# A change to a kernel

A Trainium2 kernel in Tile for eight cores. Each change is traced through the code before it is run; then its result is given, and at the end why.

## The inputs

From the reference program:

~~~python
D_MODEL = 1024
BATCH = 1
SEQ = 1024
DEPTH = 1
CHUNK = 64
N_META = 16
SWA_HEADS = 8
SWA_KV_HEADS = 2
SWA_HEAD_DIM = 64
SWA_WINDOW = 128
SWA_WIN_CHUNKS = SWA_WINDOW // CHUNK
MLA_HEADS = 4
MLA_NOPE = 128
MLA_ROPE = 64
MLA_V = 128
MLA_Q_LORA = 256
MLA_KV_LORA = 128
MLA_Q_BLOCK = 128
ROPE_BASE = 10000.0
REL_BUCKETS = 32
REL_MAX_DIST = 128
D_FF = 2816
EPS = 1e-6
NEG_INF = -1e30
SWA_Q_W = SWA_HEADS * SWA_HEAD_DIM
SWA_KV_W = SWA_KV_HEADS * SWA_HEAD_DIM
D_IN = SWA_Q_W + 2 * SWA_KV_W + MLA_Q_LORA + MLA_KV_LORA + MLA_ROPE
D_MIX_OUT = SWA_Q_W + MLA_HEADS * MLA_V
kernel_name = "hymba_swa_sink_mla_macaron"
_drawn_inputs = setup_float32
def setup_float32(seed: int = 0) -> dict:
    key = jax.random.key(0)
    ks = jax.random.split(key, 22)
    def nrm(k, shape, scale):
        return jax.random.normal(k, shape, jnp.float32) * scale
    def gain(k, shape):
        return 1.0 + 0.1 * jax.random.normal(k, shape, jnp.float32)
    return {
        "x": nrm(ks[0], (BATCH, SEQ, D_MODEL), 1.0),
        "meta_tokens": nrm(ks[1], (N_META, D_MODEL), 1.0),
        "g_ffn1": gain(ks[2], (DEPTH, D_MODEL)),
        "w1_gate": nrm(ks[3], (DEPTH, D_MODEL, D_FF), D_MODEL ** -0.5),
        "w1_up": nrm(ks[4], (DEPTH, D_MODEL, D_FF), D_MODEL ** -0.5),
        "w1_down": nrm(ks[5], (DEPTH, D_FF, D_MODEL), D_FF ** -0.5),
        "g_mix": gain(ks[6], (DEPTH, D_MODEL)),
        "w_in": nrm(ks[7], (DEPTH, D_MODEL, D_IN), D_MODEL ** -0.5),
        "sinks": nrm(ks[8], (DEPTH, SWA_HEADS), 1.0),
        "rel_bias": nrm(ks[9], (REL_BUCKETS, SWA_HEADS), 0.5),
        "g_q_lora": gain(ks[10], (DEPTH, MLA_Q_LORA)),
        "w_uq": nrm(ks[11], (DEPTH, MLA_Q_LORA, MLA_HEADS, MLA_NOPE + MLA_ROPE), MLA_Q_LORA ** -0.5),
        "g_kv_lora": gain(ks[12], (DEPTH, MLA_KV_LORA)),
        "w_uk": nrm(ks[13], (DEPTH, MLA_KV_LORA, MLA_HEADS, MLA_NOPE), MLA_KV_LORA ** -0.5),
        "w_uv": nrm(ks[14], (DEPTH, MLA_KV_LORA, MLA_HEADS, MLA_V), MLA_KV_LORA ** -0.5),
        "w_o": nrm(ks[15], (DEPTH, D_MIX_OUT, D_MODEL), D_MIX_OUT ** -0.5),
        "g_ffn2": gain(ks[16], (DEPTH, D_MODEL)),
        "w2_gate": nrm(ks[17], (DEPTH, D_MODEL, D_FF), D_MODEL ** -0.5),
        "w2_up": nrm(ks[18], (DEPTH, D_MODEL, D_FF), D_MODEL ** -0.5),
        "w2_down": nrm(ks[19], (DEPTH, D_FF, D_MODEL), D_FF ** -0.5),
        "g_final": gain(ks[20], (D_MODEL,)),
    }
def setup_float32(seed=0):
    import zlib
    import numpy as np
    out = dict(_drawn_inputs(seed))
    spreads = {}
    factors = {'sinks': 41.743, 'g_q_lora': 6.547, 'g_kv_lora': 4.594, 'rel_bias': 4.46, 'g_ffn2': 4.307}
    for name, (base, spread) in spreads.items():
        noise = np.random.default_rng([zlib.crc32(name.encode()), seed]).standard_normal(out[name].shape)
        drawn = base * np.exp(spread * noise) if base else spread * noise
        out[name] = __import__('jax').numpy.asarray(drawn.astype(out[name].dtype))
    for name, factor in factors.items():
        out[name] = (out[name] * factor).astype(out[name].dtype)
    return out
def setup_inputs():
    return {k: jnp.asarray(v).astype(jnp.bfloat16) for k, v in setup_float32(0).items()}
~~~

## The kernel

This version passes the check below. Parts that the changes do not touch are left out, as marked.

~~~python
import math
import ml_dtypes
import numpy as np
import concourse.bass as bass
import concourse.tile as tile
from concourse import mybir
from concourse.libnrt import PhysicalAddress, get_dma_mask_from_physical, logical_to_physical_core_id
BF = mybir.dt.bfloat16
F32 = mybir.dt.float32
F16 = mybir.dt.float16
ALU = mybir.AluOpType
ACTF = mybir.ActivationFunctionType
AX = mybir.AxisListType
NPBF = ml_dtypes.bfloat16
EPS = 1e-6
NEG = -1e30
PAIR = ("core_a", "core_b")
NK = 1040
NB = 208
UW = 464
BIG = 60000.0
def input_shard_spec():
    return {
        "x": (None, PAIR, None),
        "meta_tokens": (PAIR, None),
        "w1_gate": (None, None, "hbm"),
        "w1_up": (None, None, "hbm"),
        "w1_down": (None, "hbm", None),
        "w2_gate": (None, None, "hbm"),
        "w2_up": (None, None, "hbm"),
        "w2_down": (None, "hbm", None),
    }
def _bucket(rel):
    n = np.abs(rel)
    large = np.searchsorted(np.array([8, 12, 16, 23, 32, 46, 64, 91]), n, side="right") + 7
    return np.where(rel > 0, 16, 0) + np.where(n < 8, n, large)
def _tables():
    inv = (np.float32(10000.0) ** (-np.arange(0, 64, 2, dtype=np.float32) / np.float32(64))).astype(np.float32)
    cs = np.zeros((8, 128, 130), np.float32)
    onehot = np.zeros((8, 32, UW), np.float32)
    bmask = np.zeros((8, 128, NB), np.float32)
    kmask = np.zeros((8, 2, NK), np.float32)
    for c in range(8):
# ... lines 44 to 62 left out
def kernel(tc: tile.TileContext, ins: dict, outs: list) -> None:
# ... lines 64 to 70 left out
    d_id = nc.inline_tensor(np.eye(128).astype(NPBF), name="t_id")
    d_rev = nc.inline_tensor(np.eye(128)[::-1].copy().astype(NPBF), name="t_rev")
    ind = np.zeros((2, 512), np.float32)
    ind[0] = (np.arange(512) % 128 < 64)
    ind[1] = 1 - ind[0]
    d_fold = nc.inline_tensor(np.tile(np.eye(64), (2, 2)).astype(np.float16), name="t_fold")
    d_ind = nc.inline_tensor((BIG * ind).astype(np.float16), name="t_ind")
    ORDERED = {mybir.EngineType.PE, mybir.EngineType.DVE, mybir.EngineType.Activation}
    sync_dep = mybir.DependencyInfo(mybir.DependencyClass.Sync, mybir.DependencyReason.DATA)
    def after(dma, gate):
        tc.add_manual_dep(dma.ins, gate.ins.name, sync_dep, reason="load order")
    with (
        tc.sbuf_pool(name="sb", bufs=1) as sb,
        tc.sbuf_pool(name="wk", bufs=2) as wk,
    ):
        def T(name, shape, dt=BF, tag=None):
            return sb.tile(shape, dt, name=name, tag=tag or name)
        ld = nc.sync.dma_start
        x2, mt = ins["x"][0], ins["meta_tokens"]
        xA, xB = T("xA", [128, 1024]), T("xB", [128, 1024])
        ident = T("ident", [128, 128])
        xm = T("xm", [4, 1024])
        g1b = T("g1b", [128, 8])
        tc.keep_in_program_order(nc.scalar.preload_act_table_set("natural_log_exp_and_others"))
        ld(xA[:], x2[0:128, :])
        ld(ident[:], d_id[:, :])
        ld(xB[:], x2[128:256, :])
        nc.gpsimd.dma_start(g1b[:], ins["g_ffn1"][0].rearrange("(p k) -> p k", k=8))
        nc.gpsimd.dma_start(xm[:], mt[:, :])
        vpid = nc.vector.partition_id()
        vhalf = vpid % 2
        pid = nc.sync.partition_id()
        half = pid % 2
        GCH = [(0, 1), (1, 1), (2, 3), (5, 3), (8, 3)]
        DCH = [(0, 3), (3, 4), (7, 4)]
        def load_gu(n, wgate, wup, chunks):
            ts, ds = {}, []
            for i in chunks:
                j0, w = GCH[i]
                for src, nm in ((wgate, "g"), (wup, "u")):
                    t = sb.tile([128, 8, w * 128], BF, name=f"w{n}{nm}{i}", tag=f"w{nm}{i}")
                    pat = "(p k) f -> p k f" if n == 1 else "(k p) f -> p k f"
                    ds.append(ld(t[:], src[0].rearrange(pat, k=8)[:, :, j0 * 128 : (j0 + w) * 128]))
                    ts[nm, i] = t
            return ts, ds
        def load_d(n, wdown):
            d, ds = [], []
            for i, (j0, w) in enumerate(DCH):
                t = sb.tile([128, w, 1024], BF, name=f"w{n}d{i}", tag=f"wd{i}")
                ds.append(ld(t[:], wdown[0, j0 * 128 : (j0 + w) * 128, :].rearrange("(j p) d -> p j d", p=128)))
                d.append(t)
            return d, ds
        def gpick(ts, nm, j):
            for i, (j0, w) in enumerate(GCH):
                if j0 <= j < j0 + w:
                    return ts[nm, i][:, :, (j - j0) * 128 : (j - j0 + 1) * 128]
        def dpick(ts, j):
            for t, (j0, w) in zip(ts, DCH):
                if j0 <= j < j0 + w:
                    return t[:, j - j0, :]
        relb, oh, bm = T("relb", [32, 8]), T("oh", [32, UW]), T("bm", [128, NB])
        gpid = nc.gpsimd.partition_id()
        def per_core(eng, t, d, p):
            eng.dma_start(t, d[:, :, :][bass.ds(p, 1)].rearrange("o p f -> (o p) f"))
        nc.gpsimd.dma_start(relb[:], ins["rel_bias"][:, :])
        per_core(nc.gpsimd, oh[:], d_oh, gpid)
        per_core(nc.gpsimd, bm[:], d_bm, gpid)
        w1, _ = load_gu(1, ins["w1_gate"], ins["w1_up"], range(3))
        w1x, _ = load_gu(1, ins["w1_gate"], ins["w1_up"], [3, 4])
        w1.update(w1x)
        xown = T("xown", [128, 1024])
        ld(xown[:], x2[bass.ds(half * 128, 128), :])
        xmo = T("xmo", [2, 1024])
        ld(xmo[:], mt[bass.ds(half * 2, 2), :])
        w1d, _ = load_d(1, ins["w1_down"])
        cs = T("cs", [128, 130], F32)
        per_core(nc.sync, cs[:], d_cs, pid)
        krx = T("krx", [66, NK], F16)
        per_core(nc.sync, krx[64:66], d_km, pid)
        qx = T("qx", [66, 512], F16)
        ld(qx[64:66], d_ind[:, :])
        fold = T("fold", [128, 128], F16)
        ld(fold[:], d_fold[:, :])
        rev = T("rev", [128, 128])
        ld(rev[:], d_rev[:, :])
        gb = T("gb", [128, 19])
        with nc.allow_non_contiguous_dma("small gains"):
            ld(gb[:, 0:8], ins["g_mix"][0].rearrange("(m p) -> p m", p=128))
            ld(gb[:, 8:16], ins["g_ffn2"][0].rearrange("(m p) -> p m", p=128))
            ld(gb[:, 16:18], ins["g_q_lora"][0].rearrange("(m p) -> p m", p=128))
            ld(gb[:, 18:19], ins["g_kv_lora"][0].rearrange("(m p) -> p m", p=128))
        win = T("win", [128, 8, 1216])
        win_src = ins["w_in"][0].rearrange("(k p) n -> p k n", p=128)
        ld(win[:, :, 512:1216], win_src[:, :, 512:1216])
        wuq = T("wuq", [128, 2, 4, 192])
        wuk = T("wuk", [128, 4, 128])
        snk = T("snk", [128, 8])
        epst = T("epst", [128, 1], F32)
        nc.vector.memset(epst[:], EPS)
        g1 = T("g1", [128, 8], F32)
        identh = T("identh", [128, 128], F16)
        nc.gpsimd.tensor_copy(identh[:], ident[:])
# ... lines 173 to 182 left out
        GROUP = [list(range(8))]
        def pair_send(cc, dst, src, sem):
            for arm in tc.SwitchCoreId([mybir.EngineType.Pool], n=128):
                me = arm.pa.phys
                pa = PhysicalAddress.from_phys(me ^ 1)
                cc.remote_dma(
                    dst, src, remote_sem=sem, pid=pa.pnc, routing_id=pa.rid,
                    dma_engine_mask=get_dma_mask_from_physical(me, me ^ 1),
                )
            cc.wait_inc(sem, 16, acquire=[dst])
        with tc.collective(
            replica_groups=GROUP, shared_outs=[r1[:], ckvT[:], krx[0:64], kvall[:]], sems=4,
        ) as cc:
            s_r1, s_kv, s_kr, s_ck = cc.sems
            psA_cm = tc.psum_pool(name="psA", bufs=7, reuse_waits="tile")
            psA = psA_cm.__enter__()
            def bank(pool, name, shape, dt=F32, tag="b", bufs=None):
                kw = {} if bufs is None else {"bufs": bufs}
                return pool.tile(shape, dt, name=name, tag=tag, **kw)
            def rstd(r, ss, n):
                nc.scalar.activation(r, ss, ACTF.Ln, bias=epst[0 : ss.shape[0]], scale=1.0 / n)
                nc.scalar.activation(r, r, ACTF.Exp, scale=-0.5)
            warm = T("warm", [128, 512], tag="sq1")
            nc.vector.memset(warm[:], 0.0)
            pwm = bank(psA, "pwm", [128, 512], tag="x", bufs=1)
            for _ in range(6):
                nc.tensor.matmul(pwm[:], warm[:, 0:128], warm[:], start=True, stop=True)
            xT = T("xT", [128, 8, 260], tag="hg")
            xnT = T("xnT", [128, 8, 260], F16)
            rsx = T("rsx", [128, 260], F32, tag="qn")
            jA, jV = wk.tile([128, 512], BF, name="jA", tag="jA"), wk.tile([128, 512], BF, name="jV", tag="jV")
            ssx, rx = T("ssx", [128, 2, 3], F32), T("rx", [128, 3], F32)
            dgA, dgB, dgm = T("dgA", [128, 128], F16), T("dgB", [128, 128], F16), T("dgm", [4, 4], F16)
            onesh = T("onesh", [128, 128], F16)
            nc.gpsimd.memset(onesh[:], 1.0)
            split = lambda t: t.rearrange("p k (h c) -> p k h c", h=2)
            row = lambda t: t.rearrange("p (h c) -> p h c", h=2)
            def squares(i, src, n):
                nc.scalar.activation(jA[0:n], src[:, 0:512], ACTF.Square, accum_out=ssx[0:n, 0, i : i + 1])
                nc.vector.scalar_tensor_tensor(jV[0:n], src[:, 512:1024], 1.0, src[:, 512:1024], ALU.mult, ALU.mult, accum_out=ssx[0:n, 1, i : i + 1])
            with tc.manual_schedule(engines=ORDERED):
                nc.vector.memset(ssx[:], 1.0)
                squares(0, xA, 128)
                nc.vector.tensor_copy(g1[:], g1b[:])
                ptx = [bank(psA, "ptx", [128, 2, 2, 128], BF) for _ in range(4)]
                for h, src in ((0, xA), (1, xB)):
                    for k in range(8):
                        nc.tensor.transpose(ptx[k // 2][:, k % 2, h, :], src[:, k::8], ident[:])
                ptm = bank(psA, "ptm", [128, 8, 2, 2], BF)
                for k in range(8):
                    nc.tensor.transpose(ptm[:, k].rearrange("p a b -> p (a b)"), xm[:, k::8], ident[0:4, 0:4])
                gk = g1[:].unsqueeze(2).unsqueeze(3)
                for i in range(4):
                    dst = split(xT[:, 2 * i : 2 * i + 2, :])[:, :, :, 0:128]
                    if i % 2:
                        for k in range(2):
                            nc.scalar.activation(dst[:, k], ptx[i][:, k], ACTF.Copy, scale=g1[:, 2 * i + k : 2 * i + k + 1])
                    else:
                        nc.vector.tensor_tensor(dst, ptx[i][:], gk[:, 2 * i : 2 * i + 2].to_broadcast([128, 2, 2, 128]), ALU.mult)
                        if i == 0:
                            nc.vector.tensor_tensor(split(xT[:])[:, :, :, 128:130], ptm[:], gk.to_broadcast([128, 8, 2, 2]), ALU.mult)
                squares(1, xB, 128)
                squares(2, xm, 4)
                nc.vector.tensor_tensor(rx[:], ssx[:, 0, :], ssx[:, 1, :], ALU.add)
                rstd(rx[:], rx[:], 1024)
                tc.keep_in_program_order(nc.scalar.preload_act_table(ACTF.Silu))
                nc.vector.tensor_scalar(dgA[:], ident[:], rx[:, 0:1], None, ALU.mult)
                nc.vector.tensor_scalar(dgB[:], ident[:], rx[:, 1:2], None, ALU.mult)
                nc.vector.tensor_scalar(dgm[:], ident[0:4, 0:4], rx[0:4, 2:3], None, ALU.mult)
            def normalise_x():
                prs = bank(psA, "prs", [128, 260], tag="x", bufs=1)
                nc.tensor.matmul(prs[:, 0:128], onesh[:], dgA[:], start=True, stop=True)
                nc.tensor.matmul(row(prs)[:, :, 128:130], onesh[0:4, :], dgm[:], start=True, stop=True)
                nc.tensor.matmul(prs[:, 130:258], onesh[:], dgB[:], start=True, stop=True)
                nc.vector.tensor_copy(rsx[:], prs[:])
                nc.gpsimd.tensor_tensor(split(xnT[:])[:, :, :, 128:130], split(xT[:])[:, :, :, 128:130],
                                        row(rsx)[:, :, 128:130].unsqueeze(1).to_broadcast([128, 8, 2, 2]), ALU.mult)
                for k in range(8):
                    nc.vector.scalar_tensor_tensor(row(xnT[:, k, :])[:, :, 0:128], ptx[k // 2][:, k % 2], g1[:, k : k + 1],
                                                   row(rsx)[:, :, 0:128], ALU.mult, ALU.mult)
            bias = T("bias", [128, 8, NB])
            def relative_bias():
                pb = bank(psA, "pb", [8, UW], tag="x", bufs=1)
                nc.tensor.matmul(pb[:], relb[:], oh[:], start=True, stop=True)
                ub = T("ub", [8, UW], tag="qt")
                nc.vector.tensor_copy(ub[:], pb[:])
                ud = tc.dram_tile([8, UW], BF, name="ud")
                nc.gpsimd.dma_start(ud[:, :], ub[:])
                with nc.allow_non_contiguous_dma("toeplitz"):
                    for c0, n, o in ((0, 128, 64), (128, 64, 0), (192, 16, 320)):
                        nc.gpsimd.dma_start(bias[:, :, c0 : c0 + n], bass.AP(ud.tensor, ud.offset + o, [[1, 128], [UW, 8], [1, n]]))
            hT = T("hT", [128, 11, 260])
            def gate_up(w, j, x, name):
                p = bank(psA, name, [128, 260])
                for k in range(8):
                    nc.tensor.matmul(p[:], gpick(w1, w, j)[:, k, :], x[:, k, :], start=k == 0, stop=k == 7)
                return p
            def hidden(j, pg, pu, raw):
                sg = wk.tile([128, 260], F32, name="sg", tag="sg")
                if raw:
                    gs = T("gs1_%d" % j, [128, 2, 260], F32, tag="s1")
                    nc.vector.tensor_tensor(gs[:, 0], pg[:], rsx[:], ALU.mult)
                    nc.vector.tensor_tensor(gs[:, 1], pu[:], rsx[:], ALU.mult)
                    pg, pu = gs[:, 0], gs[:, 1]
                else:
                    pg, pu = pg[:], pu[:]
                nc.scalar.activation(sg[:], pg, ACTF.Silu)
                nc.vector.tensor_tensor(hT[:, j, bass.ds(vhalf * 130, 130)], sg[:, 0:130], pu[:, 0:130], ALU.mult)
                nc.vector.tensor_tensor(hT[:, j, bass.ds(130 - vhalf * 130, 130)], sg[:, 130:260], pu[:, 130:260], ALU.mult)
            with tc.manual_schedule(engines=ORDERED):
                first = [[gate_up(w, 0, xT, "p" + w) for w in "gu"]]
                normalise_x()
                first.append([gate_up(w, 1, xT, "p" + w) for w in "gu"])
                for j in range(2):
                    hidden(j, *first[j], True)
                relative_bias()
                for j in range(2, 11):
                    hidden(j, gate_up("g", j, xnT, "pg"), gate_up("u", j, xnT, "pu"), False)
            tc.keep_in_program_order(nc.scalar.preload_act_table_set("natural_log_exp_and_others"))
            nc.gpsimd.tensor_copy(gf[:], gb[:])
            nc.gpsimd.tensor_scalar(ident2[:], ident[:], 2.0, None, ALU.mult)
            s1 = T("s1", [128, 8, 130])
            for m in range(8):
                pd = bank(psA, "pdp", [128, 130])
                for j in range(11):
                    nc.tensor.matmul(pd[:], dpick(w1d, j)[:, m * 128 : (m + 1) * 128], hT[:, j, 130:260], start=j == 0, stop=j == 10)
                if m % 2:
                    nc.scalar.activation(s1[:, m, :], pd[:], ACTF.Copy, scale=0.5)
                else:
                    nc.vector.tensor_scalar(s1[:, m, :], pd[:], 0.5, None, ALU.mult)
            pair_send(cc, r1[:], s1[:], s_r1)
            nc.gpsimd.tensor_tensor(bias[:], bias[:], bm[:].unsqueeze(1).to_broadcast([128, 8, NB]), ALU.add)
            pt = bank(psA, "ptmo", [128, 8, 2], BF)
            for k in range(8):
                nc.tensor.transpose(pt[:, k, :], xmo[:, k * 128 : (k + 1) * 128], ident[0:2, 0:2])
            xmT = T("xmT", [128, 8, 2], F32)
            nc.vector.tensor_copy(xmT[:], pt[:])
            nc.vector.tensor_tensor(r1[:, :, 128:130], r1[:, :, 128:130], xmT[:], ALU.add)
            n1T, n1L = T("n1T", [128, 8, 130]), T("n1L", [128, 8, 130], tag="xm")
            h1b, sq1 = T("h1b", [128, 8, 130]), T("sq1", [128, 8, 130])
            wkr, wqr = T("wkr", [128, 8, 128]), T("wqr", [128, 2, 4, 128])
            nc.gpsimd.tensor_copy(wkr[:, :, 0:64], win[:, :, 1152:1216])
            nc.gpsimd.tensor_copy(wkr[:, :, 64:96], win[:, :, 1184:1216])
            nc.gpsimd.tensor_copy(wkr[:, :, 96:128], win[:, :, 1152:1184])
            def proj(name, lhs, parts=(n1T,)):
                p = bank(psA, name, [128, 130])
                for i, n in enumerate(parts):
                    for k in range(8):
                        nc.tensor.matmul(p[:], lhs(k), n[:, k, :], start=i + k == 0, stop=k == 7 and i == len(parts) - 1)
                return p
            rs1, css, rkv = T("rs1", [128, 130], F32), T("css", [128, 130], F32), T("rkv", [128, 130], F32)
            kt, cr, csq = T("kt", [128, 130], F16), T("cr", [128, 130], F32), T("csq", [128, 130])
            krs, ckvs, kvs = T("krs", [64, 130], F16), T("ckvs", [128, 130], F16), T("kvs", [128, 2, 66])
            kband, vband = T("kband", [128, NB]), T("vband", [128, NB])
            wukT = T("wukT", [128, 4, 128])
            with tc.manual_schedule(engines=ORDERED):
                hs = []
                def low(m):
                    nc.vector.scalar_tensor_tensor(n1L[:, m, :], hs[m][:], gmix[:, m : m + 1], n1T[:, m, :], ALU.mult, ALU.subtract)
                for m in range(8):
                    pd = bank(psA, "pdo", [128, 130])
                    for j in range(11):
                        nc.tensor.matmul(pd[:], dpick(w1d, j)[:, m * 128 : (m + 1) * 128], hT[:, j, 0:130], start=j == 0, stop=False)
                    nc.tensor.matmul(pd[:, 0:128], xown[:, m * 128 : (m + 1) * 128], ident2[:], start=False, stop=True)
                    h = wk.tile([128, 130], F32, name="h1", tag="h1", bufs=4)
                    hs.append(h)
                    gate = nc.vector.scalar_tensor_tensor(h[:], pd[:], 0.5, r1[:, m, :], ALU.mult, ALU.add)
                    gate1 = gate if m == 0 else gate1
                    nc.scalar.activation(n1T[:, m, :], h[:], ACTF.Copy, scale=gmix[:, m : m + 1])
# ... lines 352 to 355 left out
                low(7)
                pss = bank(psA, "pss", [128, 130])
                for m in range(8):
                    nc.tensor.matmul(pss[:], ones[:], sq1[:, m, :], start=m == 0, stop=m == 7)
                rstd(rs1[:], pss[:], 1024)
                nc.gpsimd.tensor_tensor(css[:], cs[:], rs1[:], ALU.mult)
                pc = proj("pc", lambda k: win[:, k, 1024:1152], (n1T, n1L))
                nc.vector.tensor_tensor(cr[:], pc[:], rs1[:], ALU.mult)
                nc.scalar.activation(csq[:], cr[:], ACTF.Square)
                pkv = [proj("pkv", lambda k: win[:, k, c0 : c0 + 128]) for c0 in (512, 640)]
                pcs = bank(psA, "pcs", [128, 130])
                nc.tensor.matmul(pcs[:], ones[:], csq[:], start=True, stop=True)
                for i in range(2):
                    nc.vector.tensor_tensor(kvs[:, i, :], pkv[i][:, 64:130], rs1[:, 64:130], ALU.mult)
                rstd(rkv[:], pcs[:], 128)
                pk = proj("pk", lambda k: wkr[:, k, :])
                nc.vector.tensor_tensor(kband[:, 0:128], pkv[0][:, 0:128], rs1[:, 0:128], ALU.mult)
                gate2 = nc.vector.scalar_tensor_tensor(ckvs[:], cr[:], gkv, rkv[:], ALU.mult, ALU.mult)
                nc.vector.tensor_tensor(kt[:], pk[:], css[:], ALU.mult)
                pkf = bank(psA, "pkf", [128, 130])
                nc.tensor.matmul(pkf[:], fold[:], kt[:], start=True, stop=True)
                nc.scalar.copy(krs[:], pkf[0:64])
                nc.vector.tensor_tensor(vband[:, 0:128], pkv[1][:, 0:128], rs1[:, 0:128], ALU.mult)
            qld = [ld(wuk[:], ins["w_uk"][0]), ld(wuq[:], ins["w_uq"][0].rearrange("(k p) h e -> p k h e", p=128))]
            for h in range(8):
                c0 = (h % 4) * 128 + (h // 4) * 64
                qld.append(ld(win[:, :, c0 : c0 + 64], win_src[:, :, h * 64 : (h + 1) * 64]))
            sk_ap = ins["sinks"][:, :]
            qld.append(ld(snk[:], bass.AP(sk_ap.tensor, sk_ap.offset, [[0, 128], [1, 8]])))
            for d in qld:
                after(d, gate1)
            pw = bank(psA, "pw", [128, 512], BF)
            for h in range(4):
                nc.tensor.transpose(pw[:, h * 128 : (h + 1) * 128], wuk[:, h, :], ident[:])
            nc.scalar.copy(wukT[:], pw[:].rearrange("p (h n) -> p h n", h=4))
            nc.gpsimd.tensor_copy(wqr[:, :, :, 0:64], wuq[:, :, :, 128:192])
            nc.gpsimd.tensor_copy(wqr[:, :, :, 64:96], wuq[:, :, :, 160:192])
            nc.gpsimd.tensor_copy(wqr[:, :, :, 96:128], wuq[:, :, :, 128:160])
            for dst, src, sem in (
                (kvall[:], kvs[:].rearrange("p a b -> p (a b)"), s_kv),
                (ckvT[:].rearrange("p (r f) -> p r f", r=8), ckvs[:], s_ck),
                (krx[0:64].rearrange("p (r f) -> p r f", r=8), krs[:], s_kr),
            ):
                cc.remote_dma_broadcast_einops(dst, src, remote_sem=sem, repeat="R p f -> S p R f")
            cc.wait_inc(s_kv, 16, acquire=[kvall[:]])
            cc.wait_inc(s_ck, 16, acquire=[ckvT[:]])
            cc.wait_inc(s_kr, 16, acquire=[krx[0:64]])
            wuv = T("wuv", [128, 4, 128])
            w2, w2ds = load_gu(2, ins["w2_gate"], ins["w2_up"], [0, 1])
            w2ds.append(ld(wuv[:], ins["w_uv"][0]))
            wo = T("wo", [128, 8, 1024])
            wo_src = ins["w_o"][0].rearrange("(t p) n -> p t n", p=128)
            w2ds.append(ld(wo[:, 0:4, :], wo_src[:, 0:4, :]))
            w2ds.append(ld(wo[:, 4:8, :], wo_src[:, 4:8, :]))
            w2x, ds = load_gu(2, ins["w2_gate"], ins["w2_up"], [2, 3, 4])
            w2.update(w2x)
            for d in w2ds + ds:
                after(d, gate2)
            psA_cm.__exit__(None, None, None)
        psS_cm = tc.psum_pool(name="psS", bufs=4, reuse_waits="tile")
        psS = psS_cm.__enter__()
        def t_tile(name, shape, dt=F32):
            return bank(psS, name, shape, dt, tag="t")
        def sc_tile(name, shape=[128, 2, 512]):
            return bank(psS, name, shape, F32, tag="sc", bufs=2)
        qa = T("qa", [128, 8, 128])
        nc.gpsimd.memset(qa[:], 0.0)
# ... lines 423 to 429 left out
        cqg, cqs = T("cqg", [128, 2, 128], F16), T("cqs", [128, 2, 128])
        qn, qt, ql = T("qn", [128, 4, 128], F16), T("qt", [128, 4, 128], F16), T("ql", [128, 4, 128], F16)
        rq, csq2 = T("rq", [128, 128], F32), T("csq2", [128, 128], F32)
        ckvR = ckvT[:].rearrange("p (r f) -> p r f", r=8)
# ... lines 434 to 438 left out
        for a in range(2):
            nc.gpsimd.memset(psw[a][:, :, NB:256], 0.0)
        ckv = T("ckv", [128, 9, 128], F16)
        pTs = [T("pTs%d" % a, [128, 4, 2, 128], tag=("sq1", "wkr")[a]) for a in range(2)]
        nmx, nms, sm, ri, mm = (T(n, [128, 4], F32) for n in ("nmx", "nms", "sm", "ri", "mm"))
        msb = T("msb", [128, 4, 16], F32)
        pm, pTm, ols = {}, {}, {}
        def proj2(name, c0, parts):
            p = t_tile(name, [128, 128])
            for i, n in enumerate(parts):
                for k in range(8):
                    nc.tensor.matmul(p[:], win[:, k, c0 : c0 + 128], n[:, k, 0:128], start=i + k == 0, stop=k == 7 and i == len(parts) - 1)
            return p
        def latent_q(t):
            p = proj2("pq", 768 + t * 128, (n1T, n1L))
            cqr = wk.tile([128, 128], F32, name="cqr", tag="h1", bufs=4)
            nc.vector.tensor_tensor(cqr[:], p[:], rs1[:, 0:128], ALU.mult)
            nc.scalar.activation(cqg[:, t, :], cqr[:], ACTF.Copy, scale=gq[:, t : t + 1])
            nc.scalar.activation(cqs[:, t, :], cqr[:], ACTF.Square)
        def swa_q(t):
            p = proj2("pqa", t * 128, (n1T,))
            nc.vector.tensor_tensor(qa[0:64, t, :], p[0:64], rs8[0:64], ALU.mult)
            nc.vector.tensor_tensor(qa[64:128, t + 4, :], p[64:128], rs8[64:128], ALU.mult)
        def q_norm():
            pqs = t_tile("pqs", [128, 128])
            for t in range(2):
                nc.tensor.matmul(pqs[:], ones[:], cqs[:, t, :], start=t == 0, stop=t == 1)
            rstd(rq[:], pqs[:], 256)
            nc.gpsimd.tensor_tensor(csq2[:], cs[:, 0:128], rq[:], ALU.mult)
        def q_nope():
            pn = t_tile("pn", [128, 4, 128])
            for h in range(4):
                for t in range(2):
                    nc.tensor.matmul(pn[:, h, :], wuq[:, t, h, 0:128], cqg[:, t, :], start=t == 0, stop=t == 1)
            nc.scalar.copy(qn[:], pn[:])
        def q_rope():
            pr = t_tile("pr", [128, 4, 128])
            for h in range(4):
                for t in range(2):
                    nc.tensor.matmul(pr[:, h, :], wqr[:, t, h, :], cqg[:, t, :], start=t == 0, stop=t == 1)
            nc.vector.tensor_tensor(qt[:], pr[:], csq2[:].unsqueeze(1).to_broadcast([128, 4, 128]), ALU.mult)
        def q_latent():
            pl = t_tile("pl", [128, 4, 128])
            for h in range(4):
                nc.tensor.matmul(pl[:, h, :], wukT[:, h, :], qn[:, h, :], start=True, stop=True)
            nc.vector.tensor_tensor(ql[:], pl[:], rq[:].unsqueeze(1).to_broadcast([128, 4, 128]), ALU.mult)
        def q_fold():
            pqf = t_tile("pqf", [128, 512])
            nc.tensor.matmul(pqf[:], fold[:], qt[:].rearrange("p h q -> p (h q)"), start=True, stop=True)
            nc.scalar.copy(qx[0:64], pqf[0:64])
        def gathered():
            prev = (vpid + 7) % 8
            pv = kvall[:, bass.ds(prev, 1), :]
            nc.vector.tensor_copy(kband[:, 128:192], pv[:, 0, 0:64])
            nc.vector.tensor_copy(kband[:, 192:208].rearrange("p (r f) -> p r f", f=2), kvall[:, :, 64:66])
            nc.vector.tensor_copy(vx[:, 0:64], pv[:, 0, 66:130])
            nc.vector.tensor_copy(vx[:, 64:80].rearrange("p (r f) -> p r f", f=2), kvall[:, :, 130:132])
            nc.vector.tensor_copy(cm[:, 0:16].rearrange("p (r f) -> p r f", f=2), ckvR[:, :, 128:130])
        swt = {}
        def swa_scores(a):
            sc = sc_tile("sw").rearrange("p a (b c) -> p (a b) c", b=2)
            swt[a] = sc
            for i in range(4):
                nc.tensor.matmul(sc[:, i, 0:NB], rev[:], bias[:, 4 * a + i, :], start=True, stop=False)
                nc.tensor.matmul(sc[:, i, 0:NB], qa[:, 4 * a + i, :], kband[:], start=False, stop=True)
        def swa_exp(a):
            sc, c = swt[a], slice(4 * a, 4 * a + 4)
            nc.vector.tensor_reduce(mx8[:, c], sc[:, :, 0:NB], AX.X, ALU.max)
            nc.vector.tensor_tensor(mx8[:, c], mx8[:, c], snk[:, c], ALU.max)
            nc.vector.tensor_scalar(nm8[:, c], mx8[:, c], -1.0, None, ALU.mult)
            nc.gpsimd.tensor_tensor(es8[:, c], snk[:, c], nm8[:, c], ALU.add)
            for i in range(4):
                h = 4 * a + i
                nc.scalar.activation(psw[a][:, i, 0:NB], sc[:, i, 0:NB], ACTF.Exp, bias=nm8[:, h : h + 1])
            nc.scalar.activation(es8[:, c], es8[:, c], ACTF.Exp)
        def swa_turn(a):
            pt = t_tile("pts", [128, 4, 2, 128], BF)
            for i in range(4):
                for b in range(2):
                    nc.tensor.transpose(pt[:, i, b, :], psw[a][:, i, b * 128 : (b + 1) * 128], ident[:])
            nc.scalar.copy(pTs[a][:], pt[:])
        def swa_values(a):
            pos = t_tile("pos", [128, 4, 65])
            for i in range(4):
                for b in range(2):
                    nc.tensor.matmul(pos[:, i, :], pTs[a][:, i, b, :], vT[:, b, a, :], start=b == 0, stop=b == 1)
            c = slice(4 * a, 4 * a + 4)
            nc.vector.tensor_tensor(sm8[:, c], pos[:, :, 64], es8[:, c], ALU.add)
            nc.vector.reciprocal(ri8[:, c], sm8[:, c])
            nc.vector.tensor_tensor(mixq[:, a * 256 : (a + 1) * 256].rearrange("p (h d) -> p h d", h=4), pos[:, :, 0:64],
                                    ri8[:, c].unsqueeze(2).to_broadcast([128, 4, 64]), ALU.mult)
        def swa_mix():
            pt = t_tile("ptmx", [128, 4, 128], BF)
            for k in range(4):
                nc.tensor.transpose(pt[:, k, :], mixq[:, k * 128 : (k + 1) * 128], ident[:])
            nc.vector.tensor_copy(mix[:, 0:4, :], pt[:])
        def turn_v():
            pt = t_tile("ptv", [128, 2, 128], BF)
            nc.tensor.transpose(pt[:, 0, :], vband[:, 0:128], ident[:])
            nc.tensor.transpose(pt[:, 1, :], vx[:], ident[:])
            nc.scalar.copy(vT[:, :, :, 0:64], pt[:].rearrange("p b (a d) -> p b a d", a=2))
        def turn_ckv():
            pt = t_tile("ptc", [128, 8, 128], F16)
            for i in range(8):
                nc.tensor.transpose(pt[:, i, :], ckvR[:, i, 0:128], identh[:])
            nc.vector.tensor_copy(ckv[:, 0:8, :], pt[:])
            pt = t_tile("ptc9", [128, 128], F16)
            nc.tensor.transpose(pt[:], cm[:], identh[:])
            nc.vector.tensor_copy(ckv[:, 8, :], pt[:])
        def mla_meta():
            pt = t_tile("ptms", [128, 4, 16])
            for h in range(4):
                o = pt[:, h, :].rearrange("p (r f) -> p r f", f=2)
                nc.tensor.matmul(o, ql[:, h, :], ckvR[:, :, 128:130], start=True, stop=False)
                nc.tensor.matmul(o, qx[:, h * 128 : (h + 1) * 128], krR[:, :, 128:130], start=False, stop=True)
            nc.vector.tensor_copy(msb[:], pt[:])
            nc.vector.tensor_reduce(mm[:], msb[:], AX.X, ALU.max)
        def mla_scores(h):
            sc = sc_tile("sc")
            hs = slice(h, h + 1)
            for i in range(2):
                nc.tensor.matmul(sc[:, i].rearrange("p (a b) -> p a b", a=4), ql[:, h, :], ckvR[:, 4 * i : 4 * i + 4, 0:128], start=True, stop=False)
            for i in range(2):
                nc.tensor.matmul(sc[:, i].rearrange("p (a b) -> p a b", a=4), qx[:, h * 128 : (h + 1) * 128], krR[:, 4 * i : 4 * i + 4, 0:128], start=False, stop=True)
            nc.vector.tensor_reduce(nmx[:, hs], sc[:], AX.XY, ALU.max)
            nc.vector.tensor_scalar(nms[:, hs], nmx[:, hs], mm[:, hs], -scale, ALU.max, ALU.mult)
            p = T("p%d" % (h % 2), [128, 1152], F16)
            pm[h] = p
            nc.gpsimd.memset(p[:, NK:1152], 0.0)
            nc.scalar.activation(p[:, 1024:NK], msb[:, h, :], ACTF.Exp, bias=nms[:, hs], scale=scale)
            nc.scalar.activation(p[:, 0:1024].rearrange("p (a b) -> p a b", a=2), sc[:], ACTF.Exp, bias=nms[:, hs], scale=scale, accum_out=sm[:, hs])
        def mla_turn(h):
            p, hs = pm[h], slice(h, h + 1)
            pT = wk.tile([128, 9, 128], F16, name="pT", tag="pT")
# ... lines 573 to 580 left out
            s2m = wk.tile([128, 1], F32, name="s2m", tag="s2m")
            nc.vector.tensor_reduce(s2m[:], p[:, 1024:NK], AX.X, ALU.add)
            nc.vector.tensor_tensor(sm[:, hs], sm[:, hs], s2m[:], ALU.add)
            nc.vector.reciprocal(ri[:, hs], sm[:, hs])
        def mla_values(h):
            po = t_tile("po", [128, 128])
            for i in range(9):
                nc.tensor.matmul(po[:], ckv[:, i, :], pTm[h][:, i, :], start=i == 0, stop=i == 8)
            ols[h] = wk.tile([128, 128], BF, name="ol", tag="ol")
            nc.scalar.copy(ols[h][:], po[:])
        def mla_up(h):
            pu = t_tile("puv", [128, 128])
            nc.tensor.matmul(pu[:], ols[h][:], wuv[:, h, :], start=True, stop=True)
            nc.scalar.activation(mixq[:, 512 + h * 128 : 640 + h * 128], pu[:], ACTF.Copy, scale=ri[:, h : h + 1])
        def mla_mix(h):
            pt = t_tile("ptm2", [128, 128], BF)
            nc.tensor.transpose(pt[:], mixq[:, 512 + h * 128 : 640 + h * 128], ident[:])
            nc.vector.tensor_copy(mix[:, 4 + h, :], pt[:])
        pwo = []
        def wo_add(k, c):
            nc.tensor.matmul(pwo[c][:], mix[:, k, :], wo[:, k, c * 512 : (c + 1) * 512], start=k == 0, stop=k == 7)
        def residual(c):
            for m in range(4):
                nc.tensor.matmul(pwo[c][:, m * 128 : (m + 1) * 128], h1b[:, 4 * c + m, 0:128], ident[:], start=False, stop=False)
        yall = T("yall", [128, 8, 1024], tag="win")
        with tc.manual_schedule(engines=ORDERED):
# ... lines 607 to 621 left out
        with tc.collective(replica_groups=GROUP, shared_outs=[n2r, r2[:], yall[:]], sems=9) as cc:
# ... lines 623 to 674 left out
            for c in range(2):
                j2 = wk.tile([128, 512], BF, name="j2", tag="jA")
# ... lines 677 to 695 left out
            psS_cm.__exit__(None, None, None)
            psB_cm = tc.psum_pool(name="psB", bufs=8, reuse_waits="tile")
            psB = psB_cm.__enter__()
            pair_send(cc, n2r, n2[:, 0], s_n2)
# ... lines 700 to 704 left out
            def gu2(j, who):
# ... lines 706 to 712 left out
                sg = wk.tile([128, 256], F32, name="sg2", tag="sg")
                if who == 0:
                    gs = wk.tile([128, 2, 128], F32, name="gs", tag="gs")
# ... lines 716 to 723 left out
            OWN = 5
# ... lines 725 to 744 left out
            for c in range(2):
# ... lines 746 to 751 left out
                jf = wk.tile([128, 512], BF, name="jf", tag="jV")
# ... lines 753 to 777 left out
~~~

## The check

Each version is built for the chip and then run in the instruction-level simulator with its race detector on. The run must end, and the outputs must be finite and agree with the reference within bounds. A version can fail by a data race, a semaphore race, a deadlock, NaN or inf, wrong values, a read of memory that it has not written, or a refusal by the build. The simulator fills memory that was never written with NaN and refuses most reads of bytes that still belong to an earlier tile. Tile gives a tile its slot at its first write; tiles of one tag take their slots in the order in which the code first writes them, while other ready work may be reordered; a deadlock over slots is found when the kernel is built. The race detector takes semaphore waits and drains, with what follows from them, as order. Queue order serves between TensorE's matmuls and transposes, except in the row-tile case below; on another engine it does not order a compute instruction's write after an earlier compute instruction's read, whatever the distance. It also counts as data races, when nothing orders them, two engines on one PSUM bank and 32-partition quadrant, reads included; two matmuls from different row tiles of one tiling mode into one bank and quadrant; and two Pool instructions in which different Q7 cores both read or both write the same 16 partitions, the cores being counted from each operand's start partition. A wait on an engine's compute instruction covers its earlier compute instructions. Most reads of SBUF or PSUM bytes last written under another tensor's name are refused, padding included.

## Change 1, to the kernel above

~~~diff
--- before.py
+++ after.py
@@ -91,17 +91,20 @@
         ident = T("ident", [128, 128])
         xm = T("xm", [4, 1024])
         g1b = T("g1b", [128, 8])
-        tc.keep_in_program_order(nc.scalar.preload_act_table_set("natural_log_exp_and_others"))
+        for d in (
+            nc.scalar.dma_start(xB[:], x2[128:256, :]),
+            nc.scalar.dma_start(g1b[:], ins["g_ffn1"][0].rearrange("(p k) -> p k", k=8)),
+            nc.scalar.dma_start(xm[:], mt[:, :]),
+            nc.scalar.preload_act_table_set("natural_log_exp_and_others"),
+        ):
+            tc.keep_in_program_order(d)
         ld(xA[:], x2[0:128, :])
         ld(ident[:], d_id[:, :])
-        ld(xB[:], x2[128:256, :])
-        nc.gpsimd.dma_start(g1b[:], ins["g_ffn1"][0].rearrange("(p k) -> p k", k=8))
-        nc.gpsimd.dma_start(xm[:], mt[:, :])
         vpid = nc.vector.partition_id()
         vhalf = vpid % 2
         pid = nc.sync.partition_id()
         half = pid % 2
-        GCH = [(0, 1), (1, 1), (2, 3), (5, 3), (8, 3)]
+        GCH = [(0, 2), (2, 3), (5, 3), (8, 3)]
         DCH = [(0, 3), (3, 4), (7, 4)]
         def load_gu(n, wgate, wup, chunks):
             ts, ds = {}, []
@@ -135,8 +138,8 @@
         nc.gpsimd.dma_start(relb[:], ins["rel_bias"][:, :])
         per_core(nc.gpsimd, oh[:], d_oh, gpid)
         per_core(nc.gpsimd, bm[:], d_bm, gpid)
-        w1, _ = load_gu(1, ins["w1_gate"], ins["w1_up"], range(3))
-        w1x, _ = load_gu(1, ins["w1_gate"], ins["w1_up"], [3, 4])
+        w1, _ = load_gu(1, ins["w1_gate"], ins["w1_up"], range(2))
+        w1x, _ = load_gu(1, ins["w1_gate"], ins["w1_up"], [2, 3])
         w1.update(w1x)
         xown = T("xown", [128, 1024])
         ld(xown[:], x2[bass.ds(half * 128, 128), :])
@@ -220,10 +223,22 @@
             def squares(i, src, n):
                 nc.scalar.activation(jA[0:n], src[:, 0:512], ACTF.Square, accum_out=ssx[0:n, 0, i : i + 1])
                 nc.vector.scalar_tensor_tensor(jV[0:n], src[:, 512:1024], 1.0, src[:, 512:1024], ALU.mult, ALU.mult, accum_out=ssx[0:n, 1, i : i + 1])
+            bias = T("bias", [128, 8, NB])
+            def relative_bias():
+                pb = bank(psA, "pb", [8, UW], tag="x", bufs=1)
+                nc.tensor.matmul(pb[:], relb[:], oh[:], start=True, stop=True)
+                ub = T("ub", [8, UW], tag="qt")
+                nc.scalar.copy(ub[:], pb[:])
+                ud = tc.dram_tile([8, UW], BF, name="ud")
+                nc.gpsimd.dma_start(ud[:, :], ub[:])
+                with nc.allow_non_contiguous_dma("toeplitz"):
+                    for c0, n, o in ((0, 128, 64), (128, 64, 0), (192, 16, 320)):
+                        nc.gpsimd.dma_start(bias[:, :, c0 : c0 + n], bass.AP(ud.tensor, ud.offset + o, [[1, 128], [UW, 8], [1, n]]))
+                nc.gpsimd.tensor_tensor(bias[:], bias[:], bm[:].unsqueeze(1).to_broadcast([128, 8, NB]), ALU.add)
             with tc.manual_schedule(engines=ORDERED):
                 nc.vector.memset(ssx[:], 1.0)
+                nc.vector.tensor_copy(g1[:], g1b[:])
                 squares(0, xA, 128)
-                nc.vector.tensor_copy(g1[:], g1b[:])
                 ptx = [bank(psA, "ptx", [128, 2, 2, 128], BF) for _ in range(4)]
                 for h, src in ((0, xA), (1, xB)):
                     for k in range(8):
@@ -241,6 +256,7 @@
                         nc.vector.tensor_tensor(dst, ptx[i][:], gk[:, 2 * i : 2 * i + 2].to_broadcast([128, 2, 2, 128]), ALU.mult)
                         if i == 0:
                             nc.vector.tensor_tensor(split(xT[:])[:, :, :, 128:130], ptm[:], gk.to_broadcast([128, 8, 2, 2]), ALU.mult)
+                relative_bias()
                 squares(1, xB, 128)
                 squares(2, xm, 4)
                 nc.vector.tensor_tensor(rx[:], ssx[:, 0, :], ssx[:, 1, :], ALU.add)
@@ -260,17 +276,6 @@
                 for k in range(8):
                     nc.vector.scalar_tensor_tensor(row(xnT[:, k, :])[:, :, 0:128], ptx[k // 2][:, k % 2], g1[:, k : k + 1],
                                                    row(rsx)[:, :, 0:128], ALU.mult, ALU.mult)
-            bias = T("bias", [128, 8, NB])
-            def relative_bias():
-                pb = bank(psA, "pb", [8, UW], tag="x", bufs=1)
-                nc.tensor.matmul(pb[:], relb[:], oh[:], start=True, stop=True)
-                ub = T("ub", [8, UW], tag="qt")
-                nc.vector.tensor_copy(ub[:], pb[:])
-                ud = tc.dram_tile([8, UW], BF, name="ud")
-                nc.gpsimd.dma_start(ud[:, :], ub[:])
-                with nc.allow_non_contiguous_dma("toeplitz"):
-                    for c0, n, o in ((0, 128, 64), (128, 64, 0), (192, 16, 320)):
-                        nc.gpsimd.dma_start(bias[:, :, c0 : c0 + n], bass.AP(ud.tensor, ud.offset + o, [[1, 128], [UW, 8], [1, n]]))
             hT = T("hT", [128, 11, 260])
             def gate_up(w, j, x, name):
                 p = bank(psA, name, [128, 260])
@@ -290,13 +295,13 @@
                 nc.vector.tensor_tensor(hT[:, j, bass.ds(vhalf * 130, 130)], sg[:, 0:130], pu[:, 0:130], ALU.mult)
                 nc.vector.tensor_tensor(hT[:, j, bass.ds(130 - vhalf * 130, 130)], sg[:, 130:260], pu[:, 130:260], ALU.mult)
             with tc.manual_schedule(engines=ORDERED):
-                first = [[gate_up(w, 0, xT, "p" + w) for w in "gu"]]
+                pgs = [gate_up("g", j, xT, "pg") for j in range(2)]
                 normalise_x()
-                first.append([gate_up(w, 1, xT, "p" + w) for w in "gu"])
-                for j in range(2):
+                first = [(pgs[j], gate_up("u", j, xT, "pu")) for j in range(2)]
+                first.append([gate_up(w, 2, xT, "p" + w) for w in "gu"])
+                for j in range(3):
                     hidden(j, *first[j], True)
-                relative_bias()
-                for j in range(2, 11):
+                for j in range(3, 11):
                     hidden(j, gate_up("g", j, xnT, "pg"), gate_up("u", j, xnT, "pu"), False)
             tc.keep_in_program_order(nc.scalar.preload_act_table_set("natural_log_exp_and_others"))
             nc.gpsimd.tensor_copy(gf[:], gb[:])
@@ -311,7 +316,6 @@
                 else:
                     nc.vector.tensor_scalar(s1[:, m, :], pd[:], 0.5, None, ALU.mult)
             pair_send(cc, r1[:], s1[:], s_r1)
-            nc.gpsimd.tensor_tensor(bias[:], bias[:], bm[:].unsqueeze(1).to_broadcast([128, 8, NB]), ALU.add)
             pt = bank(psA, "ptmo", [128, 8, 2], BF)
             for k in range(8):
                 nc.tensor.transpose(pt[:, k, :], xmo[:, k * 128 : (k + 1) * 128], ident[0:2, 0:2])
@@ -321,9 +325,6 @@
             n1T, n1L = T("n1T", [128, 8, 130]), T("n1L", [128, 8, 130], tag="xm")
             h1b, sq1 = T("h1b", [128, 8, 130]), T("sq1", [128, 8, 130])
             wkr, wqr = T("wkr", [128, 8, 128]), T("wqr", [128, 2, 4, 128])
-            nc.gpsimd.tensor_copy(wkr[:, :, 0:64], win[:, :, 1152:1216])
-            nc.gpsimd.tensor_copy(wkr[:, :, 64:96], win[:, :, 1184:1216])
-            nc.gpsimd.tensor_copy(wkr[:, :, 96:128], win[:, :, 1152:1184])
             def proj(name, lhs, parts=(n1T,)):
                 p = bank(psA, name, [128, 130])
                 for i, n in enumerate(parts):
@@ -335,7 +336,10 @@
             krs, ckvs, kvs = T("krs", [64, 130], F16), T("ckvs", [128, 130], F16), T("kvs", [128, 2, 66])
             kband, vband = T("kband", [128, NB]), T("vband", [128, NB])
             wukT = T("wukT", [128, 4, 128])
-            with tc.manual_schedule(engines=ORDERED):
+            with tc.manual_schedule(engines=ORDERED | {mybir.EngineType.Pool}):
+                nc.gpsimd.tensor_copy(wkr[:, :, 0:64], win[:, :, 1152:1216])
+                nc.gpsimd.tensor_copy(wkr[:, :, 64:96], win[:, :, 1184:1216])
+                nc.gpsimd.tensor_copy(wkr[:, :, 96:128], win[:, :, 1152:1184])
                 hs = []
                 def low(m):
                     nc.vector.scalar_tensor_tensor(n1L[:, m, :], hs[m][:], gmix[:, m : m + 1], n1T[:, m, :], ALU.mult, ALU.subtract)
@@ -401,13 +405,13 @@
             cc.wait_inc(s_ck, 16, acquire=[ckvT[:]])
             cc.wait_inc(s_kr, 16, acquire=[krx[0:64]])
             wuv = T("wuv", [128, 4, 128])
-            w2, w2ds = load_gu(2, ins["w2_gate"], ins["w2_up"], [0, 1])
+            w2, w2ds = load_gu(2, ins["w2_gate"], ins["w2_up"], [0])
             w2ds.append(ld(wuv[:], ins["w_uv"][0]))
             wo = T("wo", [128, 8, 1024])
             wo_src = ins["w_o"][0].rearrange("(t p) n -> p t n", p=128)
             w2ds.append(ld(wo[:, 0:4, :], wo_src[:, 0:4, :]))
             w2ds.append(ld(wo[:, 4:8, :], wo_src[:, 4:8, :]))
-            w2x, ds = load_gu(2, ins["w2_gate"], ins["w2_up"], [2, 3, 4])
+            w2x, ds = load_gu(2, ins["w2_gate"], ins["w2_up"], [1, 2, 3])
             w2.update(w2x)
             for d in w2ds + ds:
                 after(d, gate2)
~~~

### Trace

**Step 1. The hunks, in order.**
- Hunk 1: `xB`, `g1b` and `xm` load from the ACT queue, held in program order before the table preload. `GCH` goes from five chunks to `[(0, 2), (2, 3), (5, 3), (8, 3)]`, so tags `wg0..3` and `wu0..3` remain.
- Hunk 2: the w1 calls take chunks 0-1, then 2-3.
- Hunk 3: `bias` and `relative_bias` move up. `ub` is copied by ACT rather than DVE, and the `bm` add joins the function. `g1` is copied before `squares(0)`.
- Hunk 4: `relative_bias()` is called after the `xT` evictions and before `squares(1)`.
- Hunks 5, 6: the old definition goes. Gate 0 and gate 1 now precede `normalise_x()`, and j=2 joins the raw path.
- Hunks 7, 8: the old `bm` add and the old `wkr` copies go.
- Hunk 9: the `wkr` copies open a manual block that now also orders Pool.
- Hunk 10: the w2 calls take `[0]`, then `[1, 2, 3]`.

**Step 2. ACT loads.** Does anything read `xB`, `g1b` or `xm` before the load lands? The readers are the `src[:, k::8]` and `xm[:, k::8]` transposes, `nc.vector.tensor_copy(g1[:], g1b[:])` and `squares`; all name the same tiles, so Tile gives each a semaphore wait. The transfers are plain: no cast, no transpose, SBUF destinations. The Trainium skill's DMA page lets ACT issue such copies through HWDGE. Its limit of 65,535 descriptors per engine is remote: `xB` has 128 rows, `g1b` 128 runs of 16 bytes, `xm` four rows. The loop variable `d` is rebound later by `for d in qld` before use there, and `load_d` has its own.

**Step 3. Chunks.** Old bytes per partition for gate chunks: widths 1+1+3+3+3 = 11, times 8 × 128 × 2 B = 22,528. New: 2+3+3+3 = 11, the same total. `gpick` for j=0: chunk 0, columns 0:128; j=1: chunk 0, 128:256; j=2: chunk 1, 0:128; j=5: chunk 2, 0:128; j=10: chunk 3, 256:384. Every j from 0 to 10 has a chunk. Calls cover 0,1,2,3 for w1 and 0 then 1,2,3 for w2, each once. Is a w2 write to `wg0` ordered after its w1 readers? It is the second tile of a one-slot tag, so it waits on the release that depends on the j=0 and j=1 matmuls, and these wait on nothing from w2. No cycle. The w2 consumer in `gu2` is partly left out, so its lookup cannot be read.

**Step 4. The "x" bank.** Order of first writes: `pwm`, `pb`, `prs`, one slot. `pwm` has no reader and is freed after its sixth matmul. `pb` is written by `nc.tensor.matmul(pb[:], relb[:], oh[:], ...)`: K=32, M=8, 464 fp32 columns = 1856 B, within one 2 KiB bank. ACT reads it in `nc.scalar.copy(ub[:], pb[:])`, PSUM to bf16 SBUF, which is legal. `prs` is written by PE in the next manual block, waiting on that copy; then DVE reads `prs` after PE. So ACT, PE and DVE on this bank form a chain of waits, and no collision remains. Can the chain close on itself? ACT order is square 0, copies of `ptx[1]` and `ptx[3]`, the `ub` copy, squares 1 and 2. The `ub` copy needs `pb`, which needs `relb`, `oh` (Pool DMAs issued without such waits), the slot that `pwm` frees and the earlier PE transposes. Those need `xA`, `xB`, `xm`, `ident`. No edge leads back to ACT.

**Step 5. Tag "b", seven slots.** First writes: `ptx0..3` (four), `ptm` (fifth), `pg0`, `pg1` (sixth, seventh). No wait is needed yet. `prs` lies in the other tag. Then `pu0`, `pu1`, `pg2`, `pu2` need four freed slots. The freeing instructions are the `xT` evictions and, for `ptx`, the eight `scalar_tensor_tensor` reads in `normalise_x`. Those need `rsx`, which needs `prs`, whose matmuls precede `pu0` on PE, and `g1`. DVE holds them before `hidden(0)`. Five slots become free (with `ptm`) for four tiles, so PE advances without `hidden`. In the loop, `pg3` can take the fifth slot and `pu3` needs `pg0`, freed by `gs[:, 0]` in `hidden(0)`, whose inputs `pg0` and `pu0` are complete. For j=10, earlier pairs have been consumed in the same way. This closes the deadlock question on all the printed waits.

**Step 6. Raw j=2.** `gs1_0`, `gs1_1`, `gs1_2` share tag `s1`, 2 × 260 × 4 = 2080 B; `s1` itself is 8 × 130 × 2 = 2080 B. `gs1_2` waits on the two `hT` products of j=1, earlier in DVE order. Value: `xT` holds x·g1 and `gs = p * rsx` multiplies each token by its own rstd, as the normalised path does before the matmul. Meta columns of `xT` are filled by the `ptm` product; columns 128:130 of each half match `row(rsx)`. Fine numerically. `xT` and `rsx` live longer; their successors `hg` and `qn` come later in order and only wait.

**Step 7. DVE start.** Program order is memset of `ssx`, `g1` copy, square 0. ACT's accumulator write into `ssx[:, 0, 0]` follows the memset by a Tile wait; DVE's own likewise. `g1` is ready before `gk` products and the ACT `scale=g1` reads. `ssx` rows 4..127 of column 2 keep 1.0, finite.

**Step 8. Bias path.** Writers of `bias`: three toeplitz DMAs covering 0:128, 128:192, 192:208, all 208 columns, then the in-place Pool add. Is the add ordered after the DMAs? Same tile, so a semaphore wait exists. `bm` was loaded by a Pool DMA earlier in the code. `ud` is written before being read through `ud.tensor`; the text of those lines is unchanged, and the DRAM read waits on the write as an access to that tensor. The DMA page warns that queue position gives no such order; the dependency rests on Tile's tracking of `ud`. `ub` uses tag `qt`, 928 B against 1024 B, still first in that tag. PE reads `bias` in `swa_scores`, after the add. Did the old spot after `pair_send` protect anything? `r1` and `s1` share nothing with `bias`, so no wait of the send depended on it.

**Step 9. Pool in the add's neighbourhood.** The add may hold Pool until the DMAs complete; the next Pool work is `xnT`'s meta product, needing `rsx`. Neither DMA needs `xnT`, so a delay only. All these operands start at partition 0, so core k touches the same 16 partitions in each. The GPSIMD warning about different cores does not apply.

**Step 10. `wkr` in the manual block.** Three copies read `win[:, :, 1152:1216]`, loaded earlier through SP columns 512:1216, and fill 0:64, 64:96, 96:128 of `wkr` before `proj("pk", ...)`. Pool then runs whatever lines 352 to 355 hold (left out), then `css`, which needs `rs1` and `cs`. Could Pool order form a cycle? The copies wait only on a load with no gate: `after(d, gate1)` covers the later `win` columns 0:512, not these. So any later Pool work is delayed, not blocked. The later `win` loads write other columns. `pair_send` stands before the block, and its wait depends on the peer's send, which needs `s1`.

**Step 11. Weighing.** No printed line shows a fault. The riskiest new access is ACT's read of `pb` in the shared "x" bank ahead of `prs`; it is closed by the one-slot tag, which makes PE's first write of `prs` wait for `nc.scalar.copy(ub[:], pb[:])`. The next risk is the seven-slot count, closed in step 5. Residual doubt lies in the omitted `gu2` lines and lines 352 to 355 under the added Pool order. The forecast is a pass.

Verdict before the run: it passes the check (chance of passing: 86 in 100).

### Result

The version deadlocked.

~~~text
concourse.bass_interp.DeadlockException: Deadlock detected!
Tile p0_1420 (needed by I-1421, InstMemset from kernel.py::571) is waiting for a slot of tag 'p0' (without tag= or offset=, a tile's tag is its name) of pool 'sb' (bufs=1); all of that tag's slots are held by p0_1336.
Tile p1_1470 (needed by I-1471, InstMemset from kernel.py::571) is waiting for a slot of tag 'p1' (without tag= or offset=, a tile's tag is its name) of pool 'sb' (bufs=1); all of that tag's slots are held by p1_1357.
Tile psw1_1119 (needed by I-1121, InstMemset from kernel.py::444) is waiting for a slot of tag 'xown' of pool 'sb' (bufs=1); all of that tag's slots are held by xown_139.
Tile w2d0_1762 (needed by I-1763, InstDMACopy from kernel.py::123) is waiting for a slot of tag 'wd0' of pool 'sb' (bufs=1); all of that tag's slots are held by w1d0_143.
Tile w2d1_1764 (needed by I-1765, InstDMACopy from kernel.py::123) is waiting for a slot of tag 'wd1' of pool 'sb' (bufs=1); all of that tag's slots are held by w1d1_145.
Tile w2d2_1766 (needed by I-1767, InstDMACopy from kernel.py::123) is waiting for a slot of tag 'wd2' of pool 'sb' (bufs=1); all of that tag's slots are held by w1d2_147.
If the tiles on a line above must be live at the same time, raise bufs= for their tag or give some of them another tag.
Core 0, ins I-105, InstDMACopy from kernel.py::95 deadlocked waiting for instruction I-108, InstLoadActFuncSet from kernel.py::98 to start in instruction I-105
Core 0, ins I-106, InstDMACopy from kernel.py::96 deadlocked waiting for instruction I-108, InstLoadActFuncSet from kernel.py::98 to start in instruction I-106
Core 0, ins I-107, InstDMACopy from kernel.py::97 deadlocked waiting for instruction I-108, InstLoadActFuncSet from kernel.py::98 to start in instruction I-107
Core 0, ins I-108, InstLoadActFuncSet from kernel.py::98 deadlocked waiting for instruction I-107, InstDMACopy from kernel.py::97 to start in instruction I-108
[cut]
~~~

## Trying a fix

In the printed part of the message (it is cut), I-105, I-106 and I-107, the ACT loads of `xB`, `g1b` and `xm`, each wait for the table preload I-108 to start, and I-108 waits for I-107. The new `for d in (...)` builds its whole tuple first, so all four instructions are traced before `tc.keep_in_program_order(d)` sees any. Judging by these edges, each call ties its instruction behind the latest other one traced on ACT: I-108 for the loads, I-107 for the preload. That closes a cycle at the head of ACT. The slot lines for `p0`, `p1`, `psw1` and `w2d0..2` name late tiles and fit a stalled program. The repair tried makes each call directly after its instruction, as every other printed call does, keeping the queue and the order.

~~~diff
--- before.py
+++ after.py
@@ -92,11 +92,8 @@
         xm = T("xm", [4, 1024])
         g1b = T("g1b", [128, 8])
-        for d in (
-            nc.scalar.dma_start(xB[:], x2[128:256, :]),
-            nc.scalar.dma_start(g1b[:], ins["g_ffn1"][0].rearrange("(p k) -> p k", k=8)),
-            nc.scalar.dma_start(xm[:], mt[:, :]),
-            nc.scalar.preload_act_table_set("natural_log_exp_and_others"),
-        ):
-            tc.keep_in_program_order(d)
+        tc.keep_in_program_order(nc.scalar.dma_start(xB[:], x2[128:256, :]))
+        tc.keep_in_program_order(nc.scalar.dma_start(g1b[:], ins["g_ffn1"][0].rearrange("(p k) -> p k", k=8)))
+        tc.keep_in_program_order(nc.scalar.dma_start(xm[:], mt[:, :]))
+        tc.keep_in_program_order(nc.scalar.preload_act_table_set("natural_log_exp_and_others"))
         ld(xA[:], x2[0:128, :])
         ld(ident[:], d_id[:, :])
~~~

With each call made at once, only earlier ACT instructions exist to be tied to, so the order runs `xB`, `g1b`, `xm`, preload without an edge back. No tile, byte or bank count changes. The first deadlock may have hidden another: the seven `b` slots with the raw j=2 pair, or the left-out lines under Pool order. The slot count of step 5 holds and the `wkr` copies wait on an ungated load, so a pass is likely. Chance of passing: 85 in 100.

The patched version passed the check.

The run confirms that calling the helper right after each instruction breaks the cycle, and shows no second fault; it was not run on a chip. The patch cures the fault for the check and keeps the ACT queue, the order of the four instructions and every other hunk. It gives up nothing of the change, and no other printed place needs the same mend. The rule the try gives for the helper is read from the edges, and the pass agrees with it. Hunks 2 to 10 passed together, so none is proven alone.

## Why change 1 failed

Instructions that each wait for the other to start can never begin; that rule comes from the message. The helper's body is not printed, so what it ties to what is inferred from the edges, and the run bears it out. Before the change the printed calls each took a single table preload at its creation, and these three loads were not passed to it, so no edge could point at a later instruction.

On a chip. The build stops while the instructions are being ordered, so no program exists and nothing reaches a chip.

The trace in hindsight. Step 2 went wrong. It tested the readers, DMA legality and even the rebinding of `d`, but passed over `tc.keep_in_program_order(d)` as harmless. Step 1's "held in program order before the table preload" is false, since the message shows all three loads waiting for the preload to start. The old line registered one instruction as it was created, and no printed call took a DMA. That difference called for asking what "program order" the helper sees at the moment of the call, and the patched version changes that moment alone.

Step 4's "No edge leads back to ACT" is false: it lists `xB` and `xm` as needs of the transposes, and both loads now sit on ACT's queue, `xm`'s (I-107) in the cycle with the preload and `xB`'s (I-105) waiting for the preload. Step 5's slot count recounts correctly, but its claim to close the deadlock question "on all the printed waits" reached only the "b" tag. Step 9's "Neither DMA" miscounts: `relative_bias` issues four, one store and three toeplitz reads. Step 11's "No printed line shows a fault" is false, since the loop that makes the cycle is printed, and the step left this helper out of the residual doubt.

To carry over. When a change gathers several new instructions and only then registers them with an ordering helper such as `tc.keep_in_program_order`, check which instructions already exist at each call and write out the edges for a cycle. The patched version registers each of the four directly after creating it.
